# A change to a kernel

A Trainium2 kernel in raw Bass. Each change is traced through the code before it is run; then its result is given, and at the end why.

## The inputs

From the reference program:

~~~python
D_MODEL = 1024
BATCH = 1
SEQ = 1024
DEPTH = 1
N_META = 16
BLOCK = 128
META_PAD = BLOCK - N_META
CONV_CH = 256
CONV_K = 31
POOL_CH = 256
POOL_WINDOWS = (2, 4, 8, 16)
POOL_GROUPS = 4
POOL_GC = POOL_CH // POOL_GROUPS
POOL_OUT = D_MODEL // POOL_GROUPS
ATT_HEADS = 4
HEAD_DIM = 128
ATT_W = ATT_HEADS * HEAD_DIM
N_BRANCH = 3
D_IN = 2 * CONV_CH + POOL_CH + 3 * ATT_W + N_BRANCH * D_MODEL
D_FF = 3 * D_MODEL
FFN_K = 3
EPS = 1e-6
kernel_name = "hybrid_conv_pool_stickbreak_gated"
_drawn_inputs = setup_inputs
def setup_inputs(seed: int = 0) -> dict:
    key = jax.random.key(seed)
    ks = jax.random.split(key, 24)
    L = DEPTH
    return {
        "x": jax.random.normal(ks[0], (BATCH, SEQ, D_MODEL), jnp.float32),
        "meta": jax.random.normal(ks[1], (N_META, D_MODEL), jnp.float32),
        "norm1": 1.0 + 0.02 * jax.random.normal(ks[2], (L, D_MODEL), jnp.float32),
        "w_in": _w(ks[3], (L, D_MODEL, D_IN), D_MODEL),
        "conv_dw_w": _w(ks[4], (L, CONV_K, CONV_CH), CONV_K),
        "conv_dw_b": 0.02 * jax.random.normal(ks[5], (L, CONV_CH), jnp.float32),
        "conv_ln_g": 1.0 + 0.02 * jax.random.normal(ks[6], (L, CONV_CH), jnp.float32),
        "conv_ln_b": 0.02 * jax.random.normal(ks[7], (L, CONV_CH), jnp.float32),
        "w_conv_out": _w(ks[8], (L, CONV_CH, D_MODEL), CONV_CH),
        "b_conv_out": 0.02 * jax.random.normal(ks[9], (L, D_MODEL), jnp.float32),
        "w_pool_grp": _w(ks[10], (L, POOL_GROUPS, POOL_GC, POOL_OUT), POOL_GC),
        "pool_scale": 1.0 + 0.02 * jax.random.normal(ks[11], (L, D_MODEL), jnp.float32),
        "w_attn_out": _w(ks[12], (L, ATT_W, D_MODEL), ATT_W),
        "w_o": _w(ks[13], (L, D_MODEL, D_MODEL), D_MODEL),
        "norm2": 1.0 + 0.02 * jax.random.normal(ks[14], (L, D_MODEL), jnp.float32),
        "w_up": _w(ks[15], (L, D_MODEL, 2 * D_FF), D_MODEL),
        "ffn_dw_w": _w(ks[16], (L, FFN_K, 2 * D_FF), FFN_K),
        "ffn_dw_b": 0.02 * jax.random.normal(ks[17], (L, 2 * D_FF), jnp.float32),
        "w_down": _w(ks[18], (L, D_FF, D_MODEL), D_FF),
        "final_norm": 1.0 + 0.02 * jax.random.normal(ks[19], (D_MODEL,), jnp.float32),
    }
def setup_inputs(seed=0):
    import zlib
    import numpy as np
    out = dict(_drawn_inputs(seed))
    spreads = {}
    factors = {'norm1': 3.889,
     'conv_dw_b': 23.767,
     'conv_ln_g': 60.136,
     'conv_ln_b': 64.0,
     'b_conv_out': 46.184,
     'pool_scale': 6.392,
     'norm2': 13.122,
     'ffn_dw_b': 12.816,
     'final_norm': 8.053}
    for name, (base, spread) in spreads.items():
        noise = np.random.default_rng([zlib.crc32(name.encode()), seed]).standard_normal(out[name].shape)
        drawn = base * np.exp(spread * noise) if base else spread * noise
        out[name] = __import__('jax').numpy.asarray(drawn.astype(out[name].dtype))
    for name, factor in factors.items():
        out[name] = (out[name] * factor).astype(out[name].dtype)
    return out
~~~

## The kernel

This version passes the check below. Parts that the changes do not touch are left out, as marked.

~~~python
import concourse.bass as bass
from concourse import mybir
from contextlib import ExitStack
def hybrid_trunk_kernel(nc, x, meta, norm1, w_in, conv_dw_w, conv_dw_b, conv_ln_g, conv_ln_b, w_conv_out,
                        b_conv_out, w_pool_grp, pool_scale, w_attn_out, w_o, norm2, w_up, ffn_dw_w,
                        ffn_dw_b, w_down, final_norm, out):
    f32, f32r = mybir.dt.float32, mybir.dt.float32r
    ALU, ACT = mybir.AluOpType, mybir.ActivationFunctionType
    COPY = ACT.Copy
    P = 128
    SEQ, DM = x.shape[1], x.shape[2]
    NMETA = meta.shape[0]
    T = NMETA + SEQ
    KC = DM // P
    NT = -(-T // P)
    TP = NT * P
    REST = T - (NT - 1) * P
    TAPS, CONV = conv_dw_w.shape[1], conv_dw_w.shape[2]
    CC = CONV // P
    GRPS, GC, GOUT = w_pool_grp.shape[1:]
    POOLC = GRPS * GC
# ... lines 22 to 24 left out
    HEADS = ATTW // DH
    FF = w_down.shape[1]
    FC = FF // P
    FTAPS = ffn_dw_w.shape[1]
# ... lines 29 to 33 left out
    GROUPS = [(i, 3) for i in range(0, NT, 3)]
    THIRD = [(i * P, min(ni * P, T - i * P)) for i, ni in GROUPS]
    NU = len(THIRD)
    TW = THIRD[0][1]
    QW = T // 4
    TILES = [(i, n) for i in range(T // QW) for n in reversed(range((QW * (i + 1) - 2) // P + 1))]
# ... lines 40 to 46 left out
    VGROUPS = [(i, 3) for i in reversed(range(0, NT, 3))]
    C_N1, C_N2, C_BC, C_PS = 0, KC, 2 * KC, 3 * KC
    C_CB = 4 * KC
    C_LG, C_LB = C_CB + CC, C_CB + 2 * CC
    C_CW = C_CB + 3 * CC
    C_FW = C_CW + TAPS * CC
    C_FB = C_FW + FTAPS * 2 * FC
    NCOL = C_FB + 2 * FC
    SLOT_Q0 = 2 * CC
    SLOT_ATT = SLOT_Q0 + 3
    SLOT_MIX = SLOT_ATT + 3 * (HEADS - 1) + POOLC // P
    SLOT_OUT = SLOT_MIX + 4 * KC
    SLOT_FFN = SLOT_OUT + KC
    HALF_SLOTS = 6 + KC // 2
    SLOT_END = SLOT_FFN + 2 * FC + FC // 3 * (KC // 2)
    UNIT_Q0 = NU * SLOT_Q0
    UNIT_ATT = UNIT_Q0 + 3 * NU
    UNIT_MIX = UNIT_ATT + NU * HEADS + NU * (SLOT_MIX - SLOT_ATT)
    UNIT_OUT = UNIT_MIX + 2 * NU * 3 * KC
    UNIT_FFN = UNIT_OUT + NU * KC
    HALF_UP, HALF_DOWN = 6 * NU, NU * KC
    HALF_UNITS = HALF_UP + HALF_DOWN
    DVE_MIX = UNIT_MIX
# ... lines 70 to 75 stand in the diff
        return UNIT_ATT + (4 * NU) * h
    def slot_left(n):
        if n < SLOT_Q0:
            return 2 * NU * (n // 2 + 1) - 1 + n % 2
        if n < SLOT_ATT:
            return UNIT_Q0 + NU * (n - SLOT_Q0 + 1)
        if n < SLOT_MIX:
            h = min((n - SLOT_ATT) // 3, HEADS - 1)
            return unit_att(h) + NU + NU * (n - slot_att(h, 0) + 1)
        if n < SLOT_OUT:
# ... lines 86 to 94 stand in the diff
        return KC * fillers(h) * min(idx, FILL_STEPS) // FILL_STEPS
    def fill_ended(h, idx):
        return range(fill_bound(h, idx - 1) // KC, fill_bound(h, idx) // KC) if idx >= 1 else range(0)
# ... lines 98 to 106 left out
    B = 4
    ctx = ExitStack()
    with ctx:
        base = [-(-nc.sbuf_base // 32) * 32]
        def place(name, shape, dtype, at):
            return nc.alloc_sbuf_tensor_at(name, shape, dtype, offset=at)
        def take(name, shape, dtype=f32):
# ... lines 114 to 116 left out
            at = base[0]
            base[0] += -(-n // 32) * 32
            return place(name, shape, dtype, at)
        ident = take("ident", [P, P])
        ones = take("ones", [P, P])
        neg_tri = take("neg_tri", [P, P], f32r)
        neg_rest = take("neg_rest", [P, P], f32r)
        cols = take("cols", [P, NCOL])
        eps = take("eps", [P, 1])
# ... lines 126 to 130 left out
        HN = base[0]
        hn_hi = take("hn_hi", [P, KC, T], f32r)
        hn_lo = take("hn_lo", [P, KC, T], f32r)
        ATT = base[0]
        att_hi = take("att_hi", [P, HEADS, T], f32r)
        att_lo = take("att_lo", [P, HEADS, T], f32r)
        R = base[0]
        U, UP = T * B, TP * B
# ... lines 139 to 177 left out
        R_MIX = R + 11 * U + KC * P * B
        mixed = place("mixed", [P, KC, T], f32, R_MIX)
        win = [place(f"win{s}", [P, LEFT + T], f32, R_MIX + s * (LEFT + T) * B) for s in range(2)]
        sq_cv = place("sq_cv", [P, CC, TW], f32, R_MIX + 2 * (LEFT + T) * B)
        std_cv = place("std_cv", [P, T], f32, R_MIX + 2 * (LEFT + T) * B + CC * TW * B)
        assert R_MIX + 2 * (LEFT + T) * B + CC * TW * B + U <= R_CV
        mix_hi = place("mix_hi", [P, KC, T], f32r, HN)
        mix_lo = place("mix_lo", [P, KC, T], f32r, HN + KC * U)
        x_again = place("x_again", [P, NT - 1, DM], f32, ATT)
        h2 = place("h2", [P, KC, T], f32, R)
        x_last = place("x_last", [P, DM], f32, R + 8 * U)
        sq_h = place("sq_h", [P, T], f32, R + 9 * U)
# ... lines 190 to 196 stand in the diff
        final_g = place("final_g", [P, DM], f32, ATT + 2 * UW * B + 4 * U)
        assert 2 * UW * B + 4 * U + DM * B <= 8 * U
        RING = 6
        g_hi = place("g_hi", [P, RING, T], f32r, R + 8 * U)
        g_lo = place("g_lo", [P, RING, T], f32r, R + 14 * U)
        sq_out = [place(f"sq_out{s}", [P, DM], f32, HN + s * DM * B) for s in range(2)]
        y_out = [place(f"y_out{s}", [P, DM], f32, HN + (2 + s) * DM * B) for s in range(3)]
        psum = ctx.enter_context(nc.psum_tensor("psum", [P, 8, 512], f32))
        PZ, PU, PO = [3, 4], [5, 6], 7
        def sem(name):
            return ctx.enter_context(nc.semaphore(name))
# ... lines 208 to 234 left out
        w_lo_done = sem("w_lo_done")
        unit_done = sem("unit_done")
        act_freed = sem("act_freed")
# ... lines 238 to 268 left out
        win_chain = sem("win_chain")
        pooled_ready = sem("pooled_ready")
        mix_chain = sem("mix_chain")
# ... lines 272 to 278 stand in the diff
        ssum_done = sem("ssum_done")
        ss2_done = sem("ss2_done")
# ... lines 281 to 286 stand in the diff
        tap_chain = sem("tap_chain")
        conv_done = sem("conv_done")
        gelu_done = sem("gelu_done")
# ... lines 290 to 394 left out
        def _(e):
            def split_lo(n):
                s = n % 2
                e.wait_ge(w_hi_done, n + 1)
                e.tensor_tensor(wl[s][:, :, :], raw[s][:, :, :], wh[s][:, :, :].bitcast(f32), ALU.subtract)\
                    .then_inc(w_lo_done, 1)
            def split_lo_at(s, n, tiles=KC):
                e.wait_ge(w_hi_done, n + 1)
                e.tensor_tensor(wl[s][:, 0:tiles, :], raw[s][:, 0:tiles, :], wh[s][:, 0:tiles, :].bitcast(f32),
                                ALU.subtract).then_inc(w_lo_done, 1)
# ... lines 405 to 448 left out
            for h in range(HEADS):
# ... lines 450 to 452 left out
                for idx in range(NS):
# ... lines 454 to 459 left out
                    e.tensor_tensor(a_lo[t % 2][:, :], att_w[t % 2][:, :], a_hi[t % 2][:, :].bitcast(f32),
                                    ALU.subtract).then_inc(a_split, 1)
                    lo_pieces(t)
            for t in range(STEPS, STEPS + 5):
# ... lines 464 to 477 stand in the diff
                for i in range(2 * chunks - 2):
                    split_lo_at(i % 2, n + i)
                for m in range(KC // 2):
                    split_lo_at(m % 2, n + (2 * chunks - 2 + m), 6)
                for i in range(2 - tail):
                    split_lo_at(i % 2, n + (2 * chunks - 2 + KC // 2 + i))
            with e.Fori(0, FC // 6 - 1) as it:
                for half in range(2):
                    split_half(it * (2 * HALF_SLOTS) + (SLOT_FFN + 4 + half * HALF_SLOTS), 3)
# ... lines 487 to 490 left out
        def _(e):
            raw_count = [0, 0]
            def split_hi(n, tiles=KC, dmas=1):
                s = n % 2
                raw_count[s] += 16 * dmas
                e.wait_ge(raw_in[s], raw_count[s])
                if n >= 2:
                    e.wait_ge(unit_done, slot_left(n - 2))
                e.activation(wh[s][:, 0:tiles, :], raw[s][:, 0:tiles, :], COPY).then_inc(w_hi_done, 1)
            def split_hi_at(s, left, raw_value, tiles=KC):
                e.wait_ge(raw_in[s], raw_value)
                e.wait_ge(unit_done, left)
                e.activation(wh[s][:, 0:tiles, :], raw[s][:, 0:tiles, :], COPY).then_inc(w_hi_done, 1)
# ... lines 504 to 517 left out
            def hn_hi_group(g):
                c0, cn = THIRD[g]
                for k in range(KC):
# ... lines 521 to 524 left out
                    e.activation(hn_hi[:, k, c0:c0 + cn], psum[:, 3 + n % 4, 0:cn], COPY,
                                 scale=cols[:, C_N1 + k:C_N1 + k + 1]).then_inc(hn_hi_done, 1)
            def token_stats(g):
                i0, ni = GROUPS[g]
# ... lines 529 to 646 left out
            def splits_mix(c, which):
                left = c * (6 * NU) + (UNIT_MIX + (NU * (which + 1) if which < 3 else 6 * NU))
                if which == 0:
                    split_hi_at(0, left, c * 32 + (RAW_MIX[0] + 16))
                if which == 1:
                    e.wait_ge(raw_in[1], c * 48 + (RAW_MIX[1] + 32))
                    e.wait_ge(unit_done, left)
                    e.activation(wh[1][:, 0:HEADS + CC, :], raw[1][:, 0:HEADS + CC, :], COPY)
                    e.activation(raw[1][:, HEADS + CC, :], pool_w[:, bass.ds(c, 1), :].rearrange("p a n -> p (a n)"),
                                 COPY)
                    e.activation(wh[1][:, HEADS + CC, :], pool_w[:, bass.ds(c, 1), :].rearrange("p a n -> p (a n)"),
                                 COPY).then_inc(w_hi_done, 1)
                if which == 2:
                    split_hi_at(0, left, c * 32 + (RAW_MIX[0] + 32))
                if which == 3:
                    split_hi_at(1, left, c * 48 + (RAW_MIX[1] + 48))
# ... lines 663 to 675 left out
            for tt, (t0, tw) in enumerate(THIRD):
                e.wait_ge(var_done, tt + 1)
                e.activation(std_cv[:, t0:t0 + tw], psum[:, (PU[1], PO, PZ[0])[tt], 0:tw], ACT.Sqrt,
                             scale=1.0 / CONV, bias=eps[:, :]).then_inc(stdc_done, 1)
# ... lines 680 to 686 left out
            splits_mix(0, 2)
            e.wait_ge(yc_done, CC)
            for cc in range(CC):
                e.activation(cv[:, cc, :], cv[:, cc, :], ACT.Silu, scale=cols[:, C_LG + cc:C_LG + cc + 1],
                             bias=cols[:, C_LB + cc:C_LB + cc + 1]).then_inc(silu_done, 1)
            for cc in range(CC):
# ... lines 693 to 751 stand in the diff
                if not isinstance(ch, int) or tile_n >= 2:
                    e.wait_ge(conv_done, tile_n - 1)
                if (not isinstance(ch, int) or ch >= 2) and which == 0:
# ... lines 755 to 767 stand in the diff
                e.activation(g[:, :], g[:, :], ACT.Gelu_apprx_tanh).then_inc(gelu_done, 1)
                e.wait_ge(prod_done, ch + 1)
                e.activation(g_hi[:, e6 % RING, :], acc[2 * (e6 % 2) + 1][:, :], COPY).then_inc(g_hi_done, 1)
            def half_body(it6, half, chunks, total_it, last=False):
                u0 = total_it * (2 * HALF_UNITS) + (UNIT_FFN + 2 * NU + half * HALF_UNITS)
                r0 = [total_it * (16 * HALF_SLOTS) + (RAW_FFN[s] + 16 + half * 8 * HALF_SLOTS) for s in range(2)]
                count = 2 * chunks + KC // 2
                for i in range(chunks):
                    e6 = 3 * half + 1 + i
                    for which in range(2):
                        up_tile(it6 + e6, e6, which, u0 + NU * (2 * i + which))
                        s = 2 * i + which
                        split_hi_at(which, u0 + NU * (s + 1), r0[which] + 16 * (s // 2 + 1),
                                    KC if s + 2 < 2 * chunks else 6)
                    gelu_and_hi(it6 + e6, e6)
                for m in range(KC // 2):
                    s = 2 * chunks + m
                    if last and m >= KC // 2 - 2:
# ... lines 786 to 794 stand in the diff
                    half_body(it * 6, half, 3, it)
            it = FC // 6 - 1
            half_body(it * 6, 0, 3, it)
            half_body(it * 6, 1, 2, it, last=True)
            def std_out(i):
                e.wait_ge(mso_done, i + 1)
                e.activation(stat[:, NT + i:NT + i + 1], stat[:, NT + i:NT + i + 1], ACT.Sqrt).then_inc(stdo_done, 1)
            for i in range(SEQ // P):
# ... lines 803 to 805 left out
                e.activation(sq_out[i % 2][:, :].rearrange("p (a n) -> p a n", a=2), psum[:, 2 * (i % 4):2 * (i % 4) + 2, :],
                             ACT.Square, accum_out=stat[:, i:i + 1]).then_inc(sso_done, 1)
# ... lines 808 to 811 left out
        def _(e):
# ... lines 813 to 817 left out
            def norm_group(g):
                i0, ni = GROUPS[g]
# ... lines 820 to 829 left out
            def hn_lo_group(g):
                c0, cn = THIRD[g]
# ... lines 832 to 849 left out
            def conv_tap(i):
# ... lines 851 to 853 left out
                src = glu[:, c, tap + half * T // 2:tap + (half + 1) * T // 2]
# ... lines 855 to 980 left out
            for c in range(CC):
# ... lines 982 to 984 left out
                while w_ < lo_w:
                    dst = win[flip]
# ... lines 987 to 989 left out
                dst = win[flip]
# ... lines 991 to 1003 left out
            for tt, (t0, tw) in enumerate(THIRD):
                e.wait_ge(stdc_done, tt + 1)
                e.reciprocal(std_cv[:, t0:t0 + tw], std_cv[:, t0:t0 + tw]).then_inc(rstdc_done, 1)
            e.wait_ge(rstdc_done, NU)
            for cc in range(CC):
                e.tensor_tensor(cv[:, cc, :], cv[:, cc, :], std_cv[:, :], ALU.mult).then_inc(yc_done, 1)
            for cc in range(CC):
# ... lines 1011 to 1020 stand in the diff
                        e.wait_ge(act_freed, c * (3 * NU) + 3 * NU)
                    e.wait_ge(unit_done, u + 1)
                    e.tensor_tensor(g2, psum[:, 0, 0:tw], g2, ALU.mult).then_inc(dve_freed, 1)
                    e.wait_ge(unit_done, u + 2)
                    e.scalar_tensor_tensor(out=g1, in0=psum[:, 1, 0:tw], scalar=ps, in1=g1,
                                           op0=ALU.mult, op1=ALU.mult).then_inc(dve_freed, 1)
                    e.wait_ge(dve_freed, c * (3 * NU) + (DVE_MIX + 3 * tt + 2))
                    e.tensor_tensor(g1, g1, g2, ALU.add).then_inc(mix_chain, 1)
                    e.wait_ge(unit_done, u + 3)
                    e.scalar_tensor_tensor(out=g0, in0=psum[:, 2, 0:tw], scalar=bc, in1=g0,
                                           op0=ALU.add, op1=ALU.mult).then_inc(dve_freed, 1)
                    e.wait_ge(dve_freed, c * (3 * NU) + (DVE_MIX + 3 * tt + 3))
# ... lines 1033 to 1085 stand in the diff
            def conv3(ch, e6, which):
                j = ch + which * FC
                tile_n = 2 * ch + which
                a_ = acc[2 * (e6 % 2) + which]
                e.wait_ge(act_freed, tile_n * NU + (ACT_FFN + NU))
                w1 = cols[:, bass.ds(j + (C_FW + 2 * FC), 1)]
                w0 = cols[:, bass.ds(j + C_FW, 1)]
                e.scalar_tensor_tensor(out=a_[:, :], in0=up[which][:, 1:1 + T], scalar=w1, in1=a_[:, :],
                                       op0=ALU.mult, op1=ALU.add).then_inc(tap_chain, 1)
                e.wait_ge(tap_chain, tile_n + 1)
                e.scalar_tensor_tensor(out=a_[:, :], in0=up[which][:, 0:T], scalar=w0, in1=a_[:, :],
                                       op0=ALU.mult, op1=ALU.add).then_inc(conv_done, 1)
            def product(ch, e6):
                g, v = acc[2 * (e6 % 2)], acc[2 * (e6 % 2) + 1]
                e.wait_ge(gelu_done, ch + 1)
                e.wait_ge(conv_done, 2 * ch + 2)
                e.tensor_tensor(v[:, :], g[:, :], v[:, :], ALU.mult).then_inc(prod_done, 1)
            def product_lo(ch, e6):
                v = acc[2 * (e6 % 2) + 1]
                e.wait_ge(g_hi_done, ch + 1)
                e.tensor_tensor(g_lo[:, e6 % RING, :], v[:, :], g_hi[:, e6 % RING, :].bitcast(f32), ALU.subtract)\
                    .then_inc(g_done, 1)
            def down(u, m):
                for tt, (t0, tw) in enumerate(THIRD):
                    e.wait_ge(unit_done, u + (NU * m + tt + 1))
                    e.tensor_tensor(h2[:, m, t0:t0 + tw], h2[:, m, t0:t0 + tw], psum[:, NU * (m % 2) + tt, 0:tw],
                                    ALU.add).then_inc(dve_freed, 1)
            def half_body(it, half, chunks):
                u = it * (2 * HALF_UNITS) + (UNIT_FFN + 2 * NU + half * HALF_UNITS + 2 * NU * chunks)
                for i in range(chunks):
                    e6 = 3 * half + 1 + i
                    ch = it * 6 + e6
                    conv3(ch, e6, 0)
                    conv3(ch, e6, 1)
# ... lines 1120 to 1122 left out
                    product(ch, e6)
                    if spread:
                        down(u, 1)
                    product_lo(ch, e6)
                for m in range(2 if chunks == 3 else 0, KC):
                    down(u, m)
            conv3(0, 0, 0)
            conv3(0, 0, 1)
            product(0, 0)
            product_lo(0, 0)
            with e.Fori(0, FC // 6 - 1) as it:
                half_body(it, 0, 3)
                half_body(it, 1, 3)
            half_body(FC // 6 - 1, 0, 3)
            half_body(FC // 6 - 1, 1, 2)
            def finish(i):
                e.wait_ge(stdo_done, i + 1)
                e.reciprocal(stat[:, NT + i:NT + i + 1], stat[:, NT + i:NT + i + 1]).then_inc(rstdo_done, 1)
# ... lines 1141 to 1145 left out
                e.scalar_tensor_tensor(out=y_out[i % 3][:, :].rearrange("p (a n) -> p a n", a=2),
                                       in0=psum[:, 2 * (i % 4):2 * (i % 4) + 2, :], scalar=stat[:, NT + i:NT + i + 1],
                                       in1=final_g[:, :].rearrange("p (a n) -> p a n", a=2),
                                       op0=ALU.mult, op1=ALU.mult).then_inc(y_done, 1)
# ... lines 1150 to 1157 left out
        def _(e):
# ... lines 1159 to 1163 left out
            def tiles(s, ks, rhs, tt, bank, j0=0, ks_rhs=None):
                t0, tw = THIRD[tt]
                for k in ks:
                    last = passes(psum[:, bank, 0:tw], (wh[s][:, k, :], wl[s][:, k, :]),
                                  (rhs[0][:, k, t0:t0 + tw], rhs[1][:, k, t0:t0 + tw]),
                                  start=k == 0, stop=k == KC - 1)
                return last
            hn = (hn_hi, hn_lo)
            e.wait_ge(params_in, 16 * 11)
            e.wait_ge(ident_set, 5)
            at = 0
# ... lines 1175 to 1178 left out
            def xn_transposes(g):
                i0, ni = GROUPS[g]
# ... lines 1181 to 1348 left out
            for pc in range(CC):
                with e.Fori(max(1, pc * KC // CC), (pc + 1) * KC // CC) as c:
                    for br in range(3):
# ... lines 1352 to 1400 stand in the diff
                    if s < 2:
                        e.wait_ge(dve_freed, downs + (NU * (s - 2) + tt + 1))
                    else:
                        e.wait_ge(act_freed, ups + (NU * (s - 2) + tt + 1))
                    last = tiles(s % 2, range(KC), hn, tt, NU * (s % 2) + tt)
                    last.then_inc(unit_done, 1)
            def half_body(it, half, chunks):
                n0 = it * (2 * HALF_SLOTS) + (SLOT_FFN + 2 + half * HALF_SLOTS)
# ... lines 1409 to 1413 left out
                for m in range(KC):
                    s = (m // 2) % 2
                    if m % 2 == 0:
                        e.wait_ge(w_lo_done, n0 + (2 * chunks + m // 2 + 1))
                    for tt, (t0, tw) in enumerate(THIRD):
                        if m < 2:
                            e.wait_ge(act_freed, ups + (NU * (2 * chunks - 2 + m) + tt + 1))
                        else:
                            e.wait_ge(dve_freed, dns + (NU * (m - 2) + tt + 1))
                        for k in range(3):
                            r = (3 * half + k) % RING
                            last = passes(psum[:, NU * (m % 2) + tt, 0:tw],
# ... lines 1426 to 1441 stand in the diff
            half_body(FC // 6 - 1, 0, 3)
            half_body(FC // 6 - 1, 1, 2)
            e.wait_ge(dve_freed, DVE_FFN + HALF_DOWN * (FC // 3))
# ... lines 1445 to 1470 left out
~~~

## The check

Each version is built for the chip and then run in the instruction-level simulator with its race detector on. The run must end, and the outputs must be finite and agree with the reference within bounds. A version can fail by a data race, a semaphore race, a deadlock, NaN or inf, wrong values, a read of memory that it has not written, or a refusal by the build. The simulator fills memory that was never written with NaN and refuses most reads of bytes that still belong to an earlier tile. The race detector takes semaphore waits and drains, with what follows from them, as order. Queue order serves between TensorE's matmuls and transposes, except in the row-tile case below; on another engine it does not order a compute instruction's write after an earlier compute instruction's read, whatever the distance. It also counts as data races, when nothing orders them, two engines on one PSUM bank and 32-partition quadrant, reads included; two matmuls from different row tiles of one tiling mode into one bank and quadrant; and two Pool instructions in which different Q7 cores both read or both write the same 16 partitions, the cores being counted from each operand's start partition. A wait on an engine's compute instruction covers its earlier compute instructions. Most reads of SBUF or PSUM bytes last written under another tensor's name are refused, padding included.

## Change 1, to the kernel above

~~~diff
--- before.py
+++ after.py
@@ -70,6 +70,11 @@
     DVE_FFN = DVE_MIX + 3 * NU * KC
     ACT_OUT = 3 * NU * KC
     ACT_FFN = ACT_OUT + NU * KC
+    OUT_ORDER = [(m, tt) for tt in range(NU) for m in (0, 1)] + \
+                [(m, tt) for m in range(2, KC - 2) for tt in range(NU)] + \
+                [(m, tt) for tt in range(NU) for m in (KC - 2, KC - 1)]
+    TAIL = NU * (KC - 2)
+    EARLY = KC // 2
     def slot_att(h, j):
         return SLOT_ATT + 3 * h + j
     def unit_att(h):
@@ -86,9 +91,9 @@
             c, j = divmod(n - SLOT_MIX, 4)
             return UNIT_MIX + 6 * NU * c + (NU * (j + 1) if j < 3 else 6 * NU)
         if n < SLOT_FFN:
-            return UNIT_OUT + (2 * NU - 1 + n - SLOT_OUT if n < SLOT_OUT + 2 else NU * (n - SLOT_OUT + 1))
+            return UNIT_OUT + OUT_ORDER.index((n - SLOT_OUT, NU - 1)) + 1
         assert n < SLOT_FFN + 2
-        return UNIT_FFN + NU * (n - SLOT_FFN + 1)
+        return UNIT_FFN + 2 * NU - 1 + n - SLOT_FFN
     def fillers(h):
         return 3 * NU if h < HEADS - 1 else NU * (POOLC // P)
     def fill_bound(h, idx):
@@ -190,7 +195,8 @@
         sq_sum = place("sq_sum", [P, T], f32, R + 10 * U)
         R_T4 = R_MIX
         rstd2 = place("rstd2", [P, T], f32, R_T4)
-        scaled = [place(f"scaled{s}", [P, 512], f32, R_T4 + U + s * 2048) for s in range(2)]
+        scaled = [place(f"scaled{s}", [P, TW], f32, R_T4 + U + s * TW * B) for s in range(5)]
+        sq_last = place("sq_last", [P, T], f32, R_T4 + U + 5 * TW * B)
         UW = -(-(FTAPS - 1 + T) // 8) * 8
         up = [place(f"up{s}", [P, UW], f32, ATT + s * UW * B) for s in range(2)]
         acc = [place(f"acc{s}", [P, T], f32, ATT + 2 * UW * B + s * U) for s in range(4)]
@@ -272,7 +278,7 @@
         mix_done = sem("mix_done")
         mix_hi_done = sem("mix_hi_done")
         mix_split = sem("mix_split")
-        h2_copied = sem("h2_copied")
+        mix_lo_early = sem("mix_lo_early")
         xt2_done = sem("xt2_done")
         res_done = sem("res_done")
         sqh_done = sem("sqh_done")
@@ -281,6 +287,7 @@
         std2_done = sem("std2_done")
         rstd2_done = sem("rstd2_done")
         scaled_done = sem("scaled_done")
+        scaled_pool = sem("scaled_pool")
         hn2_hi_done = sem("hn2_hi_done")
         hn2_done = sem("hn2_done")
         up_evac = sem("up_evac")
@@ -464,14 +471,34 @@
                 lo_pieces(t)
             e.wait_ge(o_evac, HEADS * (T // QW))
             e.memset(pool_w[:, :, :], 0.0).then_inc(pool_w_zeroed, 1)
-            with e.Fori(0, KC) as c:
+            def splits_of_chunk(c):
                 n = SLOT_MIX + c * 4
                 split_lo_at(0, n + 2)
                 split_lo_at(1, n + 3, HEADS + CC + 1)
                 split_lo_at(0, n + 4)
-                split_lo_at(1, n + 5)
-            for m in range(KC):
-                split_lo(SLOT_OUT + 2 + m)
+            with e.Fori(0, KC - 1) as c:
+                splits_of_chunk(c)
+                split_lo_at(1, SLOT_MIX + c * 4 + 5)
+            splits_of_chunk(KC - 1)
+            for tt, (t0, tw) in enumerate(THIRD):
+                e.wait_ge(mix_hi_done, 2 * tt + 1)
+                e.tensor_tensor(mix_lo[:, 0:EARLY, t0:t0 + tw], mixed[:, 0:EARLY, t0:t0 + tw],
+                                mix_hi[:, 0:EARLY, t0:t0 + tw].bitcast(f32), ALU.subtract).then_inc(mix_lo_early, 1)
+                if tt == 0:
+                    split_lo(SLOT_OUT + 1)
+            for m in range(2, KC):
+                split_lo(SLOT_OUT + m)
+            for q, (c0, cn) in enumerate(THIRD):
+                for k in range(2, KC):
+                    p_ = (KC - 2) * q + k - 2
+                    e.wait_ge(rstd2_done, q + 1)
+                    if p_ >= 3:
+                        e.wait_ge(hn2_done, (p_ - 3) // (KC - 2) * KC + 2 + (p_ - 3) % (KC - 2) + 1)
+                    e.tensor_tensor(scaled[2 + p_ % 3][:, 0:cn], h2[:, k, c0:c0 + cn], rstd2[:, c0:c0 + cn], ALU.mult)\
+                        .then_inc(scaled_pool, 1)
+                if q == 0:
+                    split_lo(SLOT_FFN)
+                    split_lo(SLOT_FFN + 1)
             split_lo(SLOT_FFN + 2)
             split_lo(SLOT_FFN + 3)
             def split_half(n, chunks, tail=0):
@@ -693,59 +720,105 @@
                 e.wait_ge(silu_done, cc + 1)
                 e.activation(s_hi[:, cc, :], cv[:, cc, :], COPY).then_inc(s_hi_done, 1)
             splits_mix(0, 3)
-            with e.Fori(1, KC) as c:
+            def mix_gates(c):
                 load_branch_tiles(c)
                 e.wait_ge(mix_done, c * NU)
                 for j in range(3 * NU):
                     gate_evac(c, j)
                     if j % NU == NU - 1:
                         splits_mix(c, j // NU)
+            with e.Fori(1, KC - 1) as c:
+                mix_gates(c)
                 splits_mix(c, 3)
-            e.wait_ge(unit_done, UNIT_OUT)
+            mix_gates(KC - 1)
+            e.wait_ge(unit_done, UNIT_OUT - 3 * NU)
             for tt, (t0, tw) in enumerate(THIRD):
+                for k0, k1 in ((0, EARLY), (EARLY, KC - 1)):
+                    e.activation(mix_hi[:, k0:k1, t0:t0 + tw], mixed[:, k0:k1, t0:t0 + tw], COPY)\
+                        .then_inc(mix_hi_done, 1)
+            def mix_hi_last(tt):
+                t0, tw = THIRD[tt]
                 e.wait_ge(mix_done, NU * (KC - 1) + tt + 1)
-                for k in range(0, KC, KC // 2):
-                    e.activation(mix_hi[:, k:k + KC // 2, t0:t0 + tw], mixed[:, k:k + KC // 2, t0:t0 + tw], COPY)\
-                        .then_inc(mix_hi_done, 1)
+                e.activation(mix_hi[:, KC - 1, t0:t0 + tw], mixed[:, KC - 1, t0:t0 + tw], COPY)\
+                    .then_inc(mix_hi_done, 1)
+            mix_hi_last(0)
+            mix_hi_last(1)
+            splits_mix(KC - 1, 3)
+            mix_hi_last(2)
             raw_count[0] = RAW_MIX[0] + 32 * KC
             raw_count[1] = RAW_MIX[1] + 48 * KC
-            order = [(m, tt) for tt in range(NU) for m in range(2)]
-            def h2_copy(i, m, tt):
-                t0, tw = THIRD[tt]
+            def h2_copy(i):
+                m, (t0, tw) = OUT_ORDER[i][0], THIRD[OUT_ORDER[i][1]]
                 e.wait_ge(unit_done, UNIT_OUT + i + 1)
-                if i == 0:
-                    e.wait_ge(mix_split, 2 * NU)
                 e.activation(h2[:, m, t0:t0 + tw], psum[:, unit_bank(i), 0:tw], COPY).then_inc(act_freed, 1)
             def square_h(m):
-                spans = [(0, T)] if m < KC - 1 else THIRD
-                for q, (c0, cn) in enumerate(spans):
-                    e.wait_ge(res_done, NU * m + (NU if m < KC - 1 else q + 1))
-                    if m >= 2 and q == 0:
-                        e.wait_ge(ssum_done, m - 1)
-                    dst = sq_sum if m == 0 else sq_h
-                    e.activation(dst[:, c0:c0 + cn], h2[:, m, c0:c0 + cn], ACT.Square).then_inc(sqh_done, 1)
-            for i, (m, tt) in enumerate(order):
-                h2_copy(i, m, tt)
-            split_hi(SLOT_OUT + 2)
+                e.wait_ge(res_done, OUT_ORDER.index((m, NU - 1)) + 1)
+                if m >= 2:
+                    e.wait_ge(ssum_done, m - 1)
+                e.activation((sq_sum if m == 0 else sq_h)[:, :], h2[:, m, :], ACT.Square).then_inc(sqh_done, 1)
+            def square_tail(tt):
+                t0, tw = THIRD[tt]
+                for b_ in range(2):
+                    e.wait_ge(res_done, TAIL + 2 * tt + b_ + 1)
+                    if tt == 0 and b_ == 0:
+                        e.wait_ge(ssum_done, KC - 3)
+                    e.activation((sq_h, sq_last)[b_][:, t0:t0 + tw], h2[:, KC - 2 + b_, t0:t0 + tw], ACT.Square)\
+                        .then_inc(sqh_done, 1)
+            def std2(q):
+                c0, cn = THIRD[q]
+                e.wait_ge(ss2_done, q + 1)
+                e.activation(rstd2[:, c0:c0 + cn], psum[:, PO, 0:cn], ACT.Sqrt, scale=1.0 / DM, bias=eps[:, :])\
+                    .then_inc(std2_done, 1)
+            def hn2_hi(q, ks):
+                c0, cn = THIRD[q]
+                for k in ks:
+                    if k < 2:
+                        e.wait_ge(scaled_done, 2 * q + k + 1)
+                        src = scaled[k]
+                    else:
+                        p_ = (KC - 2) * q + k - 2
+                        e.wait_ge(scaled_pool, p_ + 1)
+                        src = scaled[2 + p_ % 3]
+                    e.activation(hn_hi[:, k, c0:c0 + cn], src[:, 0:cn], COPY,
+                                 scale=cols[:, C_N2 + k:C_N2 + k + 1]).then_inc(hn2_hi_done, 1)
+            for i in range(2 * NU):
+                if i == 2 * NU - 1:
+                    split_hi(SLOT_OUT + 2)
+                h2_copy(i)
             split_hi(SLOT_OUT + 3)
-            for m in range(2, KC):
+            for m in range(2, KC - 2):
                 for tt in range(NU):
-                    h2_copy(NU * m + tt, m, tt)
+                    h2_copy(NU * m + tt)
                 split_hi(SLOT_OUT + m + 2)
                 if m == 2:
                     square_h(0)
                 square_h(m - 1)
-            square_h(KC - 1)
-            for q, (c0, cn) in enumerate(THIRD):
-                e.wait_ge(ss2_done, q + 1)
-                e.activation(rstd2[:, c0:c0 + cn], psum[:, PZ[0] + q, 0:cn], ACT.Sqrt, scale=1.0 / DM,
-                             bias=eps[:, :]).then_inc(std2_done, 1)
-                for k in range(KC):
-                    n = q * KC + k
-                    e.wait_ge(scaled_done, n + 1)
-                    e.activation(hn_hi[:, k, c0:c0 + cn], scaled[n % 2][:, 0:cn], COPY,
-                                 scale=cols[:, C_N2 + k:C_N2 + k + 1]).then_inc(hn2_hi_done, 1)
+            h2_copy(TAIL)
+            h2_copy(TAIL + 1)
+            square_h(KC - 3)
+            e.preload_act_table_set("sqrt_and_others")
+            square_tail(0)
+            h2_copy(TAIL + 2)
+            std2(0)
+            hn2_hi(0, range(0, 4))
+            h2_copy(TAIL + 3)
+            square_tail(1)
+            split_hi(SLOT_OUT + KC)
+            h2_copy(TAIL + 4)
+            hn2_hi(0, range(4, KC))
+            split_hi(SLOT_OUT + KC + 1)
+            h2_copy(TAIL + 5)
+            square_tail(2)
+            for q in (1, 2):
+                std2(q)
+                hn2_hi(q, range(KC))
             RAW_FFN = list(raw_count)
+            def up_third(e6, which, tt, w2, bb):
+                t0, tw = THIRD[tt]
+                bank = psum[:, NU * which + tt, 0:tw]
+                e.activation(up[which][:, FTAPS - 1 + t0:FTAPS - 1 + t0 + tw], bank, COPY)
+                e.activation(acc[2 * (e6 % 2) + which][:, t0:t0 + tw], bank, ACT.Identity, scale=w2, bias=bb)\
+                    .then_inc(act_freed, 1)
             def up_tile(ch, e6, which, u):
                 j = ch + which * FC
                 tile_n = 2 * ch + which
@@ -755,13 +828,9 @@
                     e.wait_ge(g_done, ch - 1)
                 w2 = cols[:, bass.ds(j + (C_FW + (FTAPS - 1) * 2 * FC), 1)]
                 bb = cols[:, bass.ds(j + C_FB, 1)]
-                dst = acc[2 * (e6 % 2) + which]
-                for tt, (t0, tw) in enumerate(THIRD):
+                for tt in range(NU):
                     e.wait_ge(unit_done, u + (tt + 1))
-                    bank = psum[:, NU * which + tt, 0:tw]
-                    e.activation(up[which][:, FTAPS - 1 + t0:FTAPS - 1 + t0 + tw], bank, COPY)
-                    last = e.activation(dst[:, t0:t0 + tw], bank, ACT.Identity, scale=w2, bias=bb)
-                    last.then_inc(act_freed, 1)
+                    up_third(e6, which, tt, w2, bb)
             def gelu_and_hi(ch, e6):
                 g = acc[2 * (e6 % 2)]
                 e.wait_ge(conv_done, 2 * ch + 1)
@@ -786,9 +855,14 @@
                         break
                     tiles = 6 if s + 2 < count else KC
                     split_hi_at(s % 2, u0 + (2 * NU * chunks + 2 * NU * (m + 1)), r0[s % 2] + 16 * (s // 2 + 1), tiles)
-            for which in range(2):
-                up_tile(0, 0, which, UNIT_FFN + NU * which)
-                split_hi_at(which, slot_left(SLOT_FFN + which), RAW_FFN[which] + 16)
+            for u in range(2 * NU):
+                which, j = u % 2, (u % 2) * FC
+                if u == 2 * NU - 1:
+                    split_hi_at(0, slot_left(SLOT_FFN), RAW_FFN[0] + 16)
+                e.wait_ge(unit_done, UNIT_FFN + u + 1)
+                at = j + C_FW + (FTAPS - 1) * 2 * FC
+                up_third(0, which, u // 2, cols[:, at:at + 1], cols[:, C_FB + j:C_FB + j + 1])
+            split_hi_at(1, slot_left(SLOT_FFN + 1), RAW_FFN[1] + 16)
             gelu_and_hi(0, 0)
             with e.Fori(0, FC // 6 - 1) as it:
                 for half in range(2):
@@ -1011,10 +1085,11 @@
                 e.wait_ge(s_hi_done, cc + 1)
                 e.tensor_tensor(s_lo[:, cc, :], cv[:, cc, :], s_hi[:, cc, :].bitcast(f32), ALU.subtract)\
                     .then_inc(s_ready, 1)
-            def mix_chunk(c):
+            def mix_chunk(c, thirds=range(NU)):
                 bc = cols[:, bass.ds(c + C_BC, 1)]
                 ps = cols[:, bass.ds(c + C_PS, 1)]
-                for tt, (t0, tw) in enumerate(THIRD):
+                for tt in thirds:
+                    t0, tw = THIRD[tt]
                     g0, g1, g2 = (gate[:, br, t0:t0 + tw] for br in range(3))
                     u = c * (6 * NU) + (UNIT_MIX + 3 * NU + 3 * tt)
                     if tt == 0:
@@ -1033,53 +1108,79 @@
                     e.wait_ge(mix_chain, c * NU + (tt + 1))
                     e.tensor_tensor(mixed[:, bass.ds(c, 1), t0:t0 + tw].rearrange("p a n -> p (a n)"), g0, g1, ALU.add)\
                         .then_inc(mix_done, 1)
-            with e.Fori(0, KC) as c:
+            with e.Fori(0, KC - 1) as c:
                 mix_chunk(c)
-            for tt, (t0, tw) in enumerate(THIRD):
-                for b_, k in enumerate(range(0, KC, KC // 2)):
-                    e.wait_ge(mix_hi_done, 2 * tt + b_ + 1)
-                    e.tensor_tensor(mix_lo[:, k:k + KC // 2, t0:t0 + tw], mixed[:, k:k + KC // 2, t0:t0 + tw],
-                                    mix_hi[:, k:k + KC // 2, t0:t0 + tw].bitcast(f32), ALU.subtract)\
-                        .then_inc(mix_split, 1)
-            for m in range(KC):
-                for g, (c0, cn) in enumerate(THIRD):
-                    n = NU * m + g
-                    e.wait_ge(xt2_done, n + 1)
-                    e.wait_ge(act_freed, ACT_OUT + (2 * NU if m < 2 else NU * (m + 1)))
-                    e.tensor_tensor(h2[:, m, c0:c0 + cn], h2[:, m, c0:c0 + cn], psum[:, PZ[0] + n % 5, 0:cn], ALU.add)\
-                        .then_inc(res_done, 1)
+            def mix_lo_part(k0, k1, tt, hi_count):
+                t0, tw = THIRD[tt]
+                e.wait_ge(mix_hi_done, hi_count)
+                e.tensor_tensor(mix_lo[:, k0:k1, t0:t0 + tw], mixed[:, k0:k1, t0:t0 + tw],
+                                mix_hi[:, k0:k1, t0:t0 + tw].bitcast(f32), ALU.subtract).then_inc(mix_split, 1)
+            for tt in range(NU):
+                mix_chunk(KC - 1, [tt])
+                mix_lo_part(EARLY, KC - 1, tt, 2 * tt + 2)
+                mix_lo_part(KC - 1, KC, tt, 2 * NU + tt + 1)
+            def residual(i):
+                m, (t0, tw) = OUT_ORDER[i][0], THIRD[OUT_ORDER[i][1]]
+                e.wait_ge(xt2_done, i + 1)
+                e.wait_ge(act_freed, ACT_OUT + i + 1)
+                e.tensor_tensor(h2[:, m, t0:t0 + tw], h2[:, m, t0:t0 + tw], psum[:, PZ[0] + i % 5, 0:tw], ALU.add)\
+                    .then_inc(res_done, 1)
+            def sum_tail(tt):
+                t0, tw = THIRD[tt]
+                for b_ in range(2):
+                    e.wait_ge(sqh_done, KC - 2 + 2 * tt + b_ + 1)
+                    if b_ == 1:
+                        e.wait_ge(ssum_done, KC - 3 + 2 * tt + 1)
+                    elif tt == 0:
+                        e.wait_ge(ssum_done, KC - 3)
+                    e.tensor_tensor(sq_sum[:, t0:t0 + tw], sq_sum[:, t0:t0 + tw], (sq_h, sq_last)[b_][:, t0:t0 + tw],
+                                    ALU.add).then_inc(ssum_done, 1)
+            def rstd2_of(q):
+                c0, cn = THIRD[q]
+                e.wait_ge(std2_done, q + 1)
+                e.reciprocal(rstd2[:, c0:c0 + cn], rstd2[:, c0:c0 + cn]).then_inc(rstd2_done, 1)
+                e.wait_ge(rstd2_done, q + 1)
+                for k in range(2):
+                    if q >= 1:
+                        e.wait_ge(hn2_done, KC * (q - 1) + k + 1)
+                    e.tensor_tensor(scaled[k][:, 0:cn], h2[:, k, c0:c0 + cn], rstd2[:, c0:c0 + cn], ALU.mult)\
+                        .then_inc(scaled_done, 1)
+            def hn2_lo(q, ks):
+                c0, cn = THIRD[q]
+                for k in ks:
+                    src = scaled[k] if k < 2 else scaled[2 + ((KC - 2) * q + k - 2) % 3]
+                    e.wait_ge(hn2_hi_done, KC * q + k + 1)
+                    e.scalar_tensor_tensor(out=hn_lo[:, k, c0:c0 + cn], in0=src[:, 0:cn],
+                                           scalar=cols[:, C_N2 + k:C_N2 + k + 1],
+                                           in1=hn_hi[:, k, c0:c0 + cn].bitcast(f32),
+                                           op0=ALU.mult, op1=ALU.subtract).then_inc(hn2_done, 1)
+            for m in range(KC - 2):
+                for j in range(NU):
+                    residual(NU * m + j)
                 if m >= 2:
                     mm = m - 1
                     e.wait_ge(sqh_done, mm + 1)
                     if mm >= 2:
                         e.wait_ge(ssum_done, mm - 1)
                     e.tensor_tensor(sq_sum[:, :], sq_sum[:, :], sq_h[:, :], ALU.add).then_inc(ssum_done, 1)
-            for q, (c0, cn) in enumerate(THIRD):
-                e.wait_ge(sqh_done, KC - 1 + q + 1)
-                if q == 0:
-                    e.wait_ge(ssum_done, KC - 2)
-                e.tensor_tensor(sq_sum[:, c0:c0 + cn], sq_sum[:, c0:c0 + cn], sq_h[:, c0:c0 + cn], ALU.add)\
-                    .then_inc(ssum_done, 1)
-            for q, (c0, cn) in enumerate(THIRD):
-                e.wait_ge(std2_done, q + 1)
-                e.reciprocal(rstd2[:, c0:c0 + cn], rstd2[:, c0:c0 + cn]).then_inc(rstd2_done, 1)
-                e.wait_ge(rstd2_done, q + 1)
-                def lo_of(n):
-                    k = n % KC
-                    e.wait_ge(hn2_hi_done, n + 1)
-                    e.scalar_tensor_tensor(out=hn_lo[:, k, c0:c0 + cn], in0=scaled[n % 2][:, 0:cn],
-                                           scalar=cols[:, C_N2 + k:C_N2 + k + 1],
-                                           in1=hn_hi[:, k, c0:c0 + cn].bitcast(f32),
-                                           op0=ALU.mult, op1=ALU.subtract).then_inc(hn2_done, 1)
-                for k in range(KC):
-                    n = q * KC + k
-                    if n >= 2:
-                        e.wait_ge(hn2_done, n - 1)
-                    e.tensor_tensor(scaled[n % 2][:, 0:cn], h2[:, k, c0:c0 + cn], rstd2[:, c0:c0 + cn], ALU.mult)\
-                        .then_inc(scaled_done, 1)
-                    if k >= 1:
-                        lo_of(n - 1)
-                lo_of(q * KC + KC - 1)
+            residual(TAIL)
+            residual(TAIL + 1)
+            e.wait_ge(sqh_done, KC - 2)
+            e.wait_ge(ssum_done, KC - 4)
+            e.tensor_tensor(sq_sum[:, :], sq_sum[:, :], sq_h[:, :], ALU.add).then_inc(ssum_done, 1)
+            sum_tail(0)
+            residual(TAIL + 2)
+            rstd2_of(0)
+            hn2_lo(0, range(0, 4))
+            residual(TAIL + 3)
+            sum_tail(1)
+            hn2_lo(0, range(4, KC))
+            residual(TAIL + 4)
+            residual(TAIL + 5)
+            sum_tail(2)
+            for q in (1, 2):
+                rstd2_of(q)
+                hn2_lo(q, range(KC))
             for s in range(2):
                 e.memset(up[s][:, 0:FTAPS - 1], 0.0).then_inc(up_pads_set, 1)
             e.wait_ge(up_pads_set, 2)
@@ -1352,49 +1453,46 @@
                         for tt in range(NU):
                             gate_unit(c, br, tt)
                     branch_units(c, pc)
-            def out_unit(i, m, tt):
-                n = SLOT_OUT + m
-                if i < 2 * NU:
-                    for b_ in range(2):
-                        e.wait_ge(mix_split, 2 * tt + b_ + 1)
+            def out_unit(i):
+                m, tt = OUT_ORDER[i]
+                if i < 2 * NU and m == 0:
+                    e.wait_ge(mix_lo_early, tt + 1)
+                    e.wait_ge(mix_split, 2 * tt + 2)
                 if i < NU:
                     e.wait_ge(dve_freed, DVE_FFN - NU + i + 1)
                 else:
                     e.wait_ge(act_freed, ACT_OUT + i - NU + 1)
-                e.wait_ge(w_lo_done, n + 1)
+                e.wait_ge(w_lo_done, SLOT_OUT + m + 1)
                 last = tiles(m % 2, range(KC), (mix_hi, mix_lo), tt, unit_bank(i))
                 last.then_inc(unit_done, 1)
-            def x_transposes(m):
-                for g, (i0, ni) in enumerate(GROUPS):
-                    n = NU * m + g
-                    if n >= 5:
-                        e.wait_ge(res_done, n - 4)
-                    for i in range(i0, i0 + ni):
-                        if i < NT - 1:
-                            last = e.transpose(psum[:, PZ[0] + n % 5, (i - i0) * P:(i - i0 + 1) * P],
-                                               x_again[:, i, m * P:(m + 1) * P], ident[:, :])
-                        else:
-                            last = e.transpose(psum[:, PZ[0] + n % 5, (i - i0) * P:(i - i0) * P + REST], x_last[0:REST, m * P:(m + 1) * P],
-                                               ident[0:REST, 0:REST])
-                    last.then_inc(xt2_done, 1)
-            i = 0
-            for tt in range(NU):
-                for m in range(2):
-                    out_unit(i, m, tt)
-                    i += 1
+            def x_transposes(i):
+                m, (i0, ni) = OUT_ORDER[i][0], GROUPS[OUT_ORDER[i][1]]
+                if i >= 5:
+                    e.wait_ge(res_done, i - 4)
+                for tile in range(i0, i0 + ni):
+                    r, src = (P, x_again[:, tile, :]) if tile < NT - 1 else (REST, x_last[0:REST, :])
+                    at = (tile - i0) * P
+                    last = e.transpose(psum[:, PZ[0] + i % 5, at:at + r], src[:, m * P:(m + 1) * P], ident[0:r, 0:r])
+                last.then_inc(xt2_done, 1)
+            def sum_of_squares(q):
+                c0, cn = THIRD[q]
+                e.wait_ge(ssum_done, KC - 3 + 2 * q + 2)
+                if q >= 1:
+                    e.wait_ge(std2_done, q)
+                e.matmul(psum[:, PO, 0:cn], ones[:, :], sq_sum[:, c0:c0 + cn], start=True, stop=True)\
+                    .then_inc(ss2_done, 1)
+            for i in range(2 * NU):
+                out_unit(i)
             e.wait_ge(x_again_in, 64)
-            x_transposes(0)
-            x_transposes(1)
-            for m in range(2, KC):
-                for tt in range(NU):
-                    out_unit(i, m, tt)
-                    i += 1
-                x_transposes(m)
-            for q, (c0, cn) in enumerate(THIRD):
-                e.wait_ge(ssum_done, KC - 2 + q + 1)
-                e.wait_ge(res_done, NU * KC)
-                e.matmul(psum[:, PZ[0] + q, 0:cn], ones[:, :], sq_sum[:, c0:c0 + cn], start=True, stop=True)\
-                    .then_inc(ss2_done, 1)
+            for i in range(2 * NU):
+                x_transposes(i)
+            for i in range(2 * NU, NU * KC):
+                out_unit(i)
+                x_transposes(i)
+                if i == TAIL + 2:
+                    sum_of_squares(0)
+                if i == TAIL + 4:
+                    sum_of_squares(1)
             def up_tile(n, s, ups, downs):
                 e.wait_ge(w_lo_done, n + s + 1)
                 for tt in range(NU):
@@ -1426,16 +1524,17 @@
                                           (wh[s][:, 2 * k + m % 2, :], wl[s][:, 2 * k + m % 2, :]),
                                           (g_hi[:, r, t0:t0 + tw], g_lo[:, r, t0:t0 + tw]), k == 0, k == 2)
                         last.then_inc(unit_done, 1)
-            for which in range(2):
-                n = SLOT_FFN + which
-                e.wait_ge(w_lo_done, n + 1)
-                for tt in range(NU):
-                    if which == 0:
-                        e.wait_ge(hn2_done, KC * (tt + 1))
-                    if which == 0:
-                        e.wait_ge(act_freed, ACT_FFN + NU * (which - 1) + tt + 1)
-                    last = tiles(which, range(KC), hn, tt, NU * which + tt)
-                    last.then_inc(unit_done, 1)
+            for u in range(2 * NU):
+                which, tt = u % 2, u // 2
+                if tt == 0:
+                    e.wait_ge(w_lo_done, SLOT_FFN + which + 1)
+                if which == 0:
+                    e.wait_ge(hn2_done, KC * (tt + 1))
+                    e.wait_ge(act_freed, ACT_FFN - NU + tt + 1)
+                last = tiles(which, range(KC), hn, tt, NU * which + tt)
+                last.then_inc(unit_done, 1)
+                if u == 0:
+                    sum_of_squares(2)
             with e.Fori(0, FC // 6 - 1) as it:
                 half_body(it, 0, 3)
                 half_body(it, 1, 3)
~~~

### Trace

1. Hunks in order.
- Constants: `OUT_ORDER`, `TAIL`, `EARLY`.
- `slot_left` for the out and first FFN slots.
- SBUF: five `scaled` tiles of TW and `sq_last` at R_MIX.
- Semaphores: `h2_copied` removed; `mix_lo_early` and `scaled_pool` added.
- Pool: last mix chunk peeled, early `mix_lo`, weight splits, `scaled` products for k≥2.
- ACT: `mix_gates`, `mix_hi` in three parts, the h2 copies, squares, `std2` and `hn2_hi` interleaved.
- ACT: `up_third`, and the first up tiles in order u=0..5 with `which = u % 2`.
- DVE: last mix chunk peeled, residuals by `OUT_ORDER`, `sum_tail`, `rstd2_of`, `hn2_lo`.
- PE: `out_unit(i)`, `x_transposes(i)`, `sum_of_squares` in bank 7, first FFN units interleaved.

2. Sizes. T=1040, NT=9, REST=16, KC=8, NU=3, THIRD=(0,384),(384,384),(768,272), TW=384, U=4160, TAIL=18, EARLY=4. `OUT_ORDER` has 6+12+6=24 entries, equal to NU*KC.

3. Space. `rstd2` 4160 + five tiles of 1536 + `sq_last` 4160 = 16000 bytes. This lies inside the 33280 bytes of `mixed`. The first writer there is `std2(0)`. It follows out units that waited on both `mix_lo_early` and `mix_split`, so all reads of `mixed` are past.

4. `mix_hi` counts. ACT makes six increments for k 0..6, then one per third for k=7. Pool waits 2tt+1 (first half), DVE waits 2tt+2 and then 7+tt. These match. Does ACT overwrite `hn_hi` too soon? `e.wait_ge(unit_done, UNIT_OUT - 3 * NU)` covers the last chunk's nine gate units, which precede its nine branch units.

5. The removed wait `mix_split >= 2*NU` before h2 copy 0: can the copy now overwrite bytes that are still read? ACT passes `mix_hi_last(2)` first, which waits `mix_done` 24, so every `mix_chunk` has ended. Can the peel deadlock? `splits_mix(KC-1, 3)` waits for unit UNIT_OUT, and DVE's `mix_chunk` of third 2 does not need `mix_hi_last(2)`. No cycle.

6. Pool `scaled` ring. p_=3 (q=0, k=5) waits `hn2_done` 3, the read of p_=0 (k=2). p_=6 (q=1, k=2) waits (3//6)*8+2+3+1=6, the read of k=5. p_=17 waits 14//6*8+2+2+1=21, the read of p_=14 (q=2, k=4). All right. DVE's own k<2 pair waits KC*(q-1)+k+1, also right. The operands are fp32 SBUF and legal on GpSimd.

7. Tail sums. `square_h` runs m=0..5, so `sqh_done` is 6; `sum_tail(0)` waits 7 and 8. `ssum_done` reaches 4 in the loop and 5 after; the tail takes it to 7, 9 and 11. `sum_of_squares(q)` waits 7, 9, 11. Bank 7 last held transpose i=19, read by `residual(19)` before `sum_tail(0)`, so the matmul is ordered after it. `std2_done` guards later reuse.

8. `hn2_hi(0, ...)` writes the bytes of `mix_hi` columns 0..383. Are they still being read? Out units 18 and 19 are the last with tt=0, and `ss2_done` 1 is issued after unit 20. For q=1, units 20 and 21 precede the matmul issued after unit 22. For q=2 all 24 units precede. These close by PE order, since matmuls complete in program order.

9. Tail deadlock. Unit 22 needs `act_freed` ACT_OUT+20, which `h2_copy(19)` gives. `split_hi(SLOT_OUT+KC)` needs 23 out units, and unit 22 is issued before `sum_of_squares(1)`. Unit 23 follows that matmul, whose squares come from `square_tail(1)`, already earlier in ACT's order. `split_hi(SLOT_OUT+KC+1)` then finds unit 24. Nothing cycles.

10. FFN banks. u=1 writes bank 3, last read by `residual(20)`, which precedes `hn2_lo(0)` and thus `hn2_done` 8 that u=0 waits for. Bank 4 (u=3) follows `hn2_done` 16 and bank 5 (u=5) follows 24, both after `residual(21)` and `residual(22)`. `sum_of_squares(2)` after u=0 needs only earlier work.

11. First up tiles on ACT. Each `up_third` adds one to `act_freed`. The base is ACT_OUT+24=ACT_FFN. Increments are: 1 = tile 0 third 0, 2 = tile 1 third 0, 3 = tile 0 third 1, 4 = tile 1 third 1, 5 = tile 0 third 2, 6 = tile 1 third 2. Who consumes them? The unchanged `conv3` has `e.wait_ge(act_freed, tile_n * NU + (ACT_FFN + NU))`. `conv3(0, 0, 0)` thus waits ACT_FFN+3, which used to mean all of tile 0. It now means only thirds 0 and 1 of tile 0.

12. Does anything else order third 2? `conv3` reads `up[0][:, 1:1+T]` and reads and writes `acc[0][:, :]`, columns 768..1039 included. ACT writes those at u=4, in `up[which][:, FTAPS - 1 + t0:...]` and `acc[...]`. The only DVE waits between `hn2_lo(2, ...)` and `conv3` are `hn2_hi_done` and `up_pads_set`. ACT's `hn2_hi` precedes u=0, so it says nothing of u=4. ACT's u=4 waits `unit_done` UNIT_FFN+5, which depends on `hn2_done` 24, not on `conv3`. Neither access is ordered after the other. The second `tap_chain` pass has the same hole. `conv3(0, 0, 1)` waits ACT_FFN+6 and is sound.

13. What does the early read find? `up[0]` and `acc[0]` overlay `x_again` at ATT, so on the likely timing these columns still hold x data under another name. That is a second symptom of the same missing order, and depends on timing. The unordered pair itself exists on every schedule.

14. Later tiles. From tile 2 on, `up_tile` is sequential per `which`, so three increments per tile match `conv3` again. The omitted PE half-body lines are not judged.

15. Weighing. The out-projection tail and the ring close by counted waits. The interleaved first up tiles break the meaning of ACT_FFN+3. The forecast is a data race between ACT's third 2 of tile 0 and DVE's `conv3(0, 0, 0)`, with a refused stale read of `x_again` bytes as the rival report.

Verdict before the run: it fails with a data race (chance of passing: 4 in 100).

### Result

The version read memory that it had not written, or went out of bounds.

~~~text
RuntimeError: Attempt to read data for sbuf tensor up0_129 (id: 86) accessed memory that's potentially conflicting with
  - x_again_117 (line 117, 
~~~

## Trying a fix

Steps 11 and 12 found the missing order, and step 13 this symptom: `up0_129` is `up[0]`, read by `conv3(0, 0, 0)`, and `x_again_117` is the older owner of its bytes. The message is cut after "line 117,". That call needs ACT_FFN+5, increment u=4.

~~~diff
--- before.py
+++ after.py
@@ -1228,4 +1228,5 @@
                 for m in range(2 if chunks == 3 else 0, KC):
                     down(u, m)
+            e.wait_ge(act_freed, ACT_FFN + 2 * NU - 1)
             conv3(0, 0, 0)
             conv3(0, 0, 1)
~~~

With ACT_FFN+5 counted, all three thirds of `up[0]` and `acc[0]` are written before DVE reads them; tile 1 already waits for ACT_FFN+6. ACT issues all six `up_third` calls before `gelu_and_hi(0, 0)` waits on `conv_done`, so no cycle arises. The next writes to banks 0 to 2 stay behind `split_hi_at(0, ...)`, which follows u=4. A fault in later code, which the failed run may not have reached, remains the main risk. Chance of passing: 88 in 100.

The patched version passed the check.

The pass confirms that the one added wait is enough for this check; the patched version was not run on a chip. It cures the fault: +5 is exactly tile 0's last third, and the interleaved filling stays. DVE gives up only starting `conv3(0, 0, 0)` after +3. No other call needs mending: `conv3(0, 0, 1)` already counts all six. The forecast's point on banks 0 to 2 leans partly on left-out lines of PE's `half_body`.

## Why change 1 failed

A count names a place in ACT's sequence of increments, not a tile. Before change 1, `up_tile` filled tile 0's three thirds in a row, so the old count covered them.

The check refuses most reads of bytes last written under another name. A chip would be harmed too (not run): by the Trainium skill, "Trainium Architecture — The Big Picture", engines run in parallel and synchronise only through semaphores, so the convolution could use stale x data in `up[0]` and `acc[0]`.

The trace in hindsight. Steps 11 and 12 found the real cause. Step 13 is true: the stale read depends on timing and the unordered pair is present on every schedule. The choice between symptoms in step 15 and the verdict went wrong: they ranked the race first. Which of them the check would report first was assumed, not traced.

The printed order favours the stale read. ACT's write at u=4 needs unit UNIT_FFN+5. For that unit PE first waits `e.wait_ge(hn2_done, KC * (tt + 1))`, which is 24, DVE's last `hn2_lo`. After that increment DVE has only two small memsets of the pads, the wait on them and the +3 wait before `conv3`. The +3 wait needs ACT's evacuations up to u=2, which follow its last `hn2_hi`; the PE unit of u=2 waits for `hn2_done` only up to 16.

Between `hn2_done` 24 and ACT's write stands a PE unit over all eight `k`, and between +3 and that write ACT's own order puts the evacuation of u=3. DVE thus most likely reads first, and it meets bytes last written as `x_again`, a case that the check names as refused.

Step 3 names the wrong first writer: `square_tail(0)` writes `sq_last` before `std2(0)` writes `rstd2`. Its conclusion stands, since `square_tail(0)` also follows the out units that waited on both semaphores.

To carry over. When a change interleaves two streams of increments on one semaphore, recompute each unchanged consumer's count as the position of the last piece it needs. If the early reader's buffer overlays an older tensor, the check may refuse a stale read before it reports the race; which comes first depends on timing.
